# A change to a kernel

A Trainium2 kernel in Tile. Each change is traced through the code before it is run; then its result is given, and at the end why.

## The inputs

From the reference program:

~~~python
D_MODEL = 2048
BATCH = 1
SEQ = 256
DEPTH = 2
HEAD_DIM = 128
N_Q_HEADS = 12
N_KV_HEADS = 4
GROUP = N_Q_HEADS // N_KV_HEADS
N_MEM_HEADS = 4
MEM_LEN = 256
WINDOW = 128
SW_BLOCK = 128
MOBA_BLOCK = 256
MOBA_TOPK = 3
MOBA_Q_CHUNK = 16
D_FF = 4 * D_MODEL
N_A_LAYERS = DEPTH // 2
N_B_LAYERS = DEPTH - N_A_LAYERS
ALPHA = (2 * DEPTH) ** 0.25
BETA = (8 * DEPTH) ** -0.25
LN_EPS = 1e-5
NEG_INF = -1e30
Q_W = N_Q_HEADS * HEAD_DIM
KV_W = N_KV_HEADS * HEAD_DIM
MQ_W = N_MEM_HEADS * HEAD_DIM
MIX_W = Q_W + MQ_W
IN_A_W = Q_W + 2 * KV_W + MQ_W
kernel_name = "yoco_swa_sink_moba_memory_deepnorm"
_drawn_inputs = setup_inputs
def setup_inputs(seed: int = 0) -> dict:
    key = jax.random.key(seed)
    ks = jax.random.split(key, 12)
    nrm = jax.random.normal
    s = D_MODEL ** -0.5
    x = nrm(ks[0], (BATCH, SEQ, D_MODEL), jnp.float32)
    mem = nrm(ks[1], (BATCH, MEM_LEN, D_MODEL), jnp.float32)
    col_a = jnp.concatenate([jnp.ones((Q_W + KV_W,)), jnp.full((KV_W,), BETA),
                             jnp.ones((MQ_W,))]).astype(jnp.float32)
    w_in_a = nrm(ks[2], (N_A_LAYERS, D_MODEL, IN_A_W), jnp.float32) * s * col_a
    sinks_a = nrm(ks[3], (N_A_LAYERS, N_Q_HEADS), jnp.float32) * 0.5
    w_q_b = nrm(ks[4], (N_B_LAYERS, D_MODEL, MIX_W), jnp.float32) * s
    col_kv = jnp.concatenate([jnp.ones((KV_W,)), jnp.full((KV_W,), BETA)]).astype(jnp.float32)
    w_kv_shared = nrm(ks[5], (D_MODEL, 2 * KV_W), jnp.float32) * s * col_kv
    col_m = jnp.concatenate([jnp.ones((MQ_W,)), jnp.full((MQ_W,), BETA)]).astype(jnp.float32)
    w_mem_kv = nrm(ks[6], (DEPTH, D_MODEL, 2 * MQ_W), jnp.float32) * s * col_m
    w_o = nrm(ks[7], (DEPTH, MIX_W, D_MODEL), jnp.float32) * (MIX_W ** -0.5) * BETA
    w_up = nrm(ks[8], (DEPTH, D_MODEL, D_FF), jnp.float32) * s
    w_down = nrm(ks[9], (DEPTH, D_FF, D_MODEL), jnp.float32) * (D_FF ** -0.5) * BETA
    ln_g = 1.0 + 0.02 * nrm(ks[10], (DEPTH, 2, D_MODEL), jnp.float32)
    ln_b = 0.02 * nrm(ks[11], (DEPTH, 2, D_MODEL), jnp.float32)
    return {"x": x, "mem": mem, "w_in_a": w_in_a, "sinks_a": sinks_a, "w_q_b": w_q_b,
            "w_kv_shared": w_kv_shared, "w_mem_kv": w_mem_kv, "w_o": w_o,
            "w_up": w_up, "w_down": w_down, "ln_g": ln_g, "ln_b": ln_b}
def setup_inputs(seed=0):
    import zlib
    import numpy as np
    out = dict(_drawn_inputs(seed))
    spreads = {}
    factors = {'mem': 4.319, 'sinks_a': 8.0, 'w_mem_kv': 3.655}
    for name, (base, spread) in spreads.items():
        noise = np.random.default_rng([zlib.crc32(name.encode()), seed]).standard_normal(out[name].shape)
        drawn = base * np.exp(spread * noise) if base else spread * noise
        out[name] = __import__('jax').numpy.asarray(drawn.astype(out[name].dtype))
    for name, factor in factors.items():
        out[name] = (out[name] * factor).astype(out[name].dtype)
    return out
~~~

## The kernel

This version passes the check below.

~~~python
from contextlib import ExitStack
import concourse.bass as bass
import concourse.tile as tile
from concourse import mybir
from concourse.masks import make_identity
from concourse._compat import with_exitstack
F32 = mybir.dt.float32
F32R = mybir.dt.float32r
I32 = mybir.dt.int32
AF = mybir.ActivationFunctionType
ALU = mybir.AluOpType
AX = mybir.AxisListType
P = 128
D = 2048
T = 256
KT = D // P
NT = T // P
HEADS = 12
KVH = 4
GROUP = HEADS // KVH
MH = 4
FF = 4 * D
CH = 2048
LAYERS = 2
WINDOW = 128
ALPHA = float((2 * LAYERS) ** 0.25)
EPS = 1e-5
SCALE = float(P) ** -0.5
SLOPES = [2.0 ** (-8.0 * (i + 1) / HEADS) for i in range(HEADS)]
FAR = -1e33
NRAW = 4
NHI = 7
NLG = 3
HOLD = 13
HOLDF = 14
class Stages:
    def __init__(self):
        self.heads = []
    def add(self, gen):
        self.heads.append([gen, 0])
    def step(self, stage):
        for h in self.heads:
            if h[1] == stage:
                next(h[0])
                h[1] += 1
                break
    def hooks(self, k0, k1, k2):
        ready = {st: any(h[1] == st for h in self.heads) for st in range(3)}
        return {k: (lambda st=st: self.step(st)) for st, k in enumerate((k0, k1, k2)) if ready[st]}
    def tail(self):
        return {k: (lambda st=st: self.step(st)) for k, st in WTAIL}
WHOOKS = (10, 14, 4)
NWARM = 2
FILL = (10, 11, 12, 16)
WTAIL = ((1, 2), (2, 0), (3, 1), (5, 2), (7, 1), (9, 2))
@with_exitstack
def trunk(ctx: ExitStack, tc: tile.TileContext, a: dict, out: bass.AP):
    nc = tc.nc
    PS = bass.MemoryType.PSUM
    const = ctx.enter_context(tc.tile_pool(name="const", bufs=1))
    wp = ctx.enter_context(tc.tile_pool(name="wp", bufs=5))
    ap_ = ctx.enter_context(tc.tile_pool(name="act", bufs=1))
    sm = ctx.enter_context(tc.tile_pool(name="sm", bufs=4))
    ps_mm = ctx.enter_context(tc.tile_pool(name="ps_mm", bufs=4, space=PS))
    ps_at = ctx.enter_context(tc.tile_pool(name="ps_at", bufs=4, space=PS))
    ident = const.tile([P, P], F32, name="ident")
    make_identity(nc, ident)
    warm = ap_.tile([P, 512], F32, name="warm", tag="lg", bufs=NLG)
    nc.vector.memset(warm, 0.0)
    ps_warm = ps_at.tile([P, 512], F32, name="ps_warm", tag="at")
    for i in range(NWARM):
        nc.tensor.matmul(ps_warm, warm[:, :P], warm, start=True, stop=True)
    def split(hi, lo, src):
        nc.scalar.copy(hi, src)
        nc.vector.tensor_tensor(lo, src, hi.bitcast(F32), ALU.subtract)
    def weights(src, parts=1):
        raw = wp.tile([P, 2048], F32, name="raw", tag="raw", bufs=NRAW)
        n = 2048 // parts
        for c in range(0, 2048, n):
            nc.sync.dma_start(raw[:, c:c + n], src[:, c:c + n])
        halves = []
        n = min(n, 1024)
        for s in range(2):
            hi = wp.tile([P, 1024], F32R, name="whi", tag="whi", bufs=NHI)
            lo = wp.tile([P, 1024], F32R, name="wlo", tag="wlo", bufs=NHI)
            for c in range(0, 1024, n):
                split(hi[:, c:c + n], lo[:, c:c + n], raw[:, s * 1024 + c:s * 1024 + c + n])
            halves.append((hi, lo))
        return halves
    def new_acts(tag, nm):
        return [ap_.tile([P, 4, 2, T], F32R, name=f"{nm}{j}", tag=f"{tag}{j}") for j in range(KT // 4)]
    def load_act(src, x, j, parts=1):
        raw = wp.tile([P, 4, T], F32, name="raw_x", tag="raw", bufs=NRAW)
        n = 4 // parts
        for k in range(0, 4, n):
            nc.sync.dma_start(raw[:, k:k + n], src[:, 4 * j + k:4 * j + k + n])
            split(x[:, k:k + n, 0], x[:, k:k + n, 1], raw[:, k:k + n])
    def load_acts(src, tag, nm):
        xt = new_acts(tag, nm)
        for j2 in range(2):
            raw = wp.tile([P, 2, 4, T], F32, name="raw", tag="raw", bufs=NRAW)
            nc.sync.dma_start(raw, src[:, 8 * j2:8 * j2 + 8].rearrange("p (j k) t -> p j k t", j=2))
            for j in range(2):
                split(xt[2 * j2 + j][:, :, 0, :], xt[2 * j2 + j][:, :, 1, :], raw[:, j])
        return xt
    def nothing():
        pass
    def wform(src, xt, hooks={}):
        halves = weights(src)
        ps = ps_mm.tile([P, 2 * T], F32, name="ps_w", tag="mm")
        for k in range(KT):
            hooks.get(k, nothing)()
            hi, lo = halves[k // 8]
            kk = (k % 8) * P
            x = xt[k // 4][:, k % 4]
            nc.tensor.matmul(ps, hi[:, kk:kk + P], x.rearrange("p s t -> p (s t)"),
                             start=(k == 0), stop=False)
            nc.tensor.matmul(ps[:, :T], lo[:, kk:kk + P], x[:, 0], start=False, stop=(k == KT - 1))
        return ps
    def wform_sum(src, xt, dst, hooks={}):
        ps = wform(src, xt, hooks)
        sb = sm.tile([P, T], F32, name="sb", tag="sb", bufs=2)
        nc.scalar.copy(sb, ps[:, T:])
        nc.vector.tensor_tensor(dst, ps[:, :T], sb, ALU.add)
    def aform(srcs, xts, hold=0, hooks={}):
        ps = [ps_mm.tile([P, 512], F32, name="ps_a", tag="mm") for _ in range(NT)]
        n = len(srcs)
        def mms(t, k, hi, lo):
            xh = xts[k // 4][:, k % 4, 0, t * P:(t + 1) * P]
            xl = xts[k // 4][:, k % 4, 1, t * P:(t + 1) * P]
            st, en = k == 0, k == 4 * n - 1
            nc.tensor.matmul(ps[t], xh, hi, start=st, stop=False)
            nc.tensor.matmul(ps[t], xh, lo, start=False, stop=False)
            nc.tensor.matmul(ps[t], xl, hi, start=False, stop=en)
        late = []
        for i, src in enumerate(srcs):
            halves = weights(src)
            for q in range(4):
                hi, lo = halves[q // 2]
                c = slice((q % 2) * 512, (q % 2) * 512 + 512)
                args = (4 * i + q, hi[:, c], lo[:, c])
                hooks.get(4 * i + q, nothing)()
                mms(0, *args)
                if 4 * i + q >= 4 * n - hold:
                    late.append(args)
                else:
                    mms(1, *args)
        def finish():
            for args in late:
                mms(1, *args)
        return ps, finish
    def evict_v(ps, nm):
        v = ap_.tile([P, NT, 512], F32, name=nm, tag=nm)
        for t in range(NT):
            nc.scalar.copy(v[:, t], ps[t])
        return v
    def evict_mk(ps):
        mk = ap_.tile([P, MH, T], F32, name="mk", tag="mk")
        nat = [ap_.tile([P, 512], F32, name="mk_n", tag="lg", bufs=NLG) for _ in range(NT)]
        for t in range(NT):
            nc.scalar.copy(nat[t], ps[t])
        yield mk
        for t in range(NT):
            pt = ps_at.tile([P, 4, P], F32, name="pt_mk", tag="at")
            for m in range(MH):
                nc.tensor.transpose(pt[:, m], nat[t][:, m * P:(m + 1) * P], ident)
            nc.scalar.copy(mk[:, :, t * P:(t + 1) * P], pt)
        yield
    def head_out(ot, hd, lg, den, spans, v, vcol):
        rec = sm.tile([P, NT], F32, name="rec", tag="rec")
        nc.vector.reciprocal(rec, den)
        for t, (c0, n) in enumerate(spans):
            nc.vector.tensor_scalar(lg[:, c0:c0 + n], lg[:, c0:c0 + n], rec[:, t:t + 1], None, op0=ALU.mult)
        yield
        pt = ps_at.tile([P, 512], F32, name="pt", tag="at")
        pts = ap_.tile([P, 512], F32, name="pts", tag="pts", bufs=2)
        full = spans[0][1] == T
        dst = 0
        order = [(0, t) for t in range(NT)] + [(1, t) for t in range(NT) if full or t == 1]
        for s, t in order:
            c0 = spans[t][0] + s * P
            nc.tensor.transpose(pt[:, dst:dst + P], lg[:, c0:c0 + P], ident)
            dst += P
        nc.scalar.copy(pts[:, :dst], pt[:, :dst])
        yield
        po = ps_at.tile([P, 512], F32, name="po", tag="at")
        nc.tensor.matmul(po[:, :T], v[:, 0, vcol:vcol + P], pts[:, :T], start=True, stop=False)
        q0 = 0 if full else P
        nc.tensor.matmul(po[:, q0:T], v[:, 1, vcol:vcol + P], pts[:, T:dst], start=False, stop=True)
        o = ot[hd // 4]
        split(o[:, hd % 4, 0], o[:, hd % 4, 1], po[:, :T])
        yield
    def self_head(ot, hd, qt, kt, v, dist, use_sink):
        g = hd // GROUP
        ps = ps_at.tile([P, 512], F32, name="ps_s", tag="at")
        nc.tensor.matmul(ps[:, :P], qt[:, :P], kt[:, :P], start=True, stop=True)
        nc.tensor.matmul(ps[:, P:3 * P], qt[:, P:], kt, start=True, stop=True)
        lg = ap_.tile([P, 512], F32, name="lg", tag="lg", bufs=NLG)
        nc.vector.scalar_tensor_tensor(lg[:, :3 * P], dist, SLOPES[hd] / SCALE, ps[:, :3 * P],
                                       op0=ALU.mult, op1=ALU.add)
        spans = [(0, P), (P, T)]
        mx = sm.tile([P, NT], F32, name="mx", tag="mx")
        for t, (c0, n) in enumerate(spans):
            nc.vector.tensor_reduce(mx[:, t:t + 1], lg[:, c0:c0 + n], axis=AX.X, op=ALU.max)
        nm = sm.tile([P, NT], F32, name="nm", tag="nm")
        if use_sink:
            nc.vector.tensor_scalar(nm, mx, -SCALE, nsink[:, hd:hd + 1], op0=ALU.mult, op1=ALU.min)
        else:
            nc.vector.tensor_scalar(nm, mx, -SCALE, None, op0=ALU.mult)
        den = sm.tile([P, NT], F32, name="den", tag="den")
        for t, (c0, n) in enumerate(spans):
            nc.scalar.activation(lg[:, c0:c0 + n], lg[:, c0:c0 + n], AF.Exp, bias=nm[:, t:t + 1],
                                 scale=SCALE, accum_out=den[:, t:t + 1])
        if use_sink:
            es = sm.tile([P, NT], F32, name="es", tag="es")
            nc.scalar.activation(es, nm, AF.Exp, bias=sink[:, hd:hd + 1], scale=1.0)
            nc.vector.tensor_tensor(den, den, es, ALU.add)
        yield from head_out(ot, hd, lg, den, spans, v, g * P)
    def mem_head(ot, m, qt, mk, mv):
        ps = ps_at.tile([P, 512], F32, name="ps_m", tag="at")
        for t in range(NT):
            nc.tensor.matmul(ps[:, t * T:(t + 1) * T], qt[:, t * P:(t + 1) * P], mk, start=True, stop=True)
        mx = sm.tile([P, NT], F32, name="mx", tag="mx")
        nc.vector.tensor_reduce(mx, ps.rearrange("p (t s) -> p t s", t=NT), axis=AX.X, op=ALU.max)
        nm = sm.tile([P, NT], F32, name="nm", tag="nm")
        nc.vector.tensor_scalar(nm, mx, -SCALE, None, op0=ALU.mult)
        den = sm.tile([P, NT], F32, name="den", tag="den")
        lg = ap_.tile([P, 512], F32, name="lg", tag="lg", bufs=NLG)
        for t in range(NT):
            nc.scalar.activation(lg[:, t * T:(t + 1) * T], ps[:, t * T:(t + 1) * T], AF.Exp,
                                 bias=nm[:, t:t + 1], scale=SCALE, accum_out=den[:, t:t + 1])
        yield from head_out(ot, HEADS + m, lg, den, [(0, T), (T, T)], mv, m * P)
    def new_q():
        return ap_.tile([P, T], F32, name="qt", tag="qt", bufs=4)
    def ln_rows(li, places):
        rows = []
        for src, parts in zip((a["ln_g"], a["ln_b"]), places):
            pieces = []
            for pool, tag, bufs, n in parts:
                r = pool.tile([P, n], F32, name="ln_row", tag=tag, bufs=bufs)
                nc.sync.dma_start(r, bass.AP(tensor=src.tensor, offset=src.offset + li * D + 512 * len(pieces),
                                             ap=[[0, P], [1, n]]))
                pieces += [r[:, c:c + 512] for c in range(0, n, 512)]
            rows.append(pieces)
        return list(zip(*rows))
    def ln_stat(stats):
        mv = sm.tile([P, 2], F32, name="mvar", tag="mvar")
        nc.vector.bn_aggr(mv, stats)
        v = sm.tile([P, 1], F32, name="v", tag="v")
        nc.vector.tensor_scalar(v, mv[:, 1:2], EPS, None, op0=ALU.add)
        y = sm.tile([P, 1], F32, name="y", tag="y")
        nc.vector.tensor_scalar(y.bitcast(I32), v.bitcast(I32), -0.5, 1597463007.0,
                                op0=ALU.mult, op1=ALU.add)
        w = sm.tile([P, 1], F32, name="w", tag="w")
        nc.gpsimd.tensor_scalar(w, v, -0.5, None, op0=ALU.mult)
        u = sm.tile([P, 1], F32, name="u", tag="u")
        for _ in range(3):
            nc.gpsimd.tensor_scalar(u, y, y, w, op0=ALU.mult, op1=ALU.mult)
            nc.gpsimd.tensor_scalar(y, u, 1.5, y, op0=ALU.add, op1=ALU.mult)
        return mv[:, 0:1], y
    def ln_apply(ht, mean, rstd, rows, j):
        g, b = rows[j]
        c = slice(j * 512, (j + 1) * 512)
        nc.vector.scalar_tensor_tensor(ht[:, c], ht[:, c], mean, g, op0=ALU.subtract, op1=ALU.mult)
        nc.vector.scalar_tensor_tensor(ht[:, c], ht[:, c], rstd, b, op0=ALU.mult, op1=ALU.add)
    def transposed(src, xt, t, j):
        pt = ps_at.tile([P, 4, P], F32, name="pt_h", tag="at")
        for k in range(4):
            nc.tensor.transpose(pt[:, k], src[:, k * P:(k + 1) * P], ident)
        hi = xt[:, :, 0, t * P:(t + 1) * P]
        nc.scalar.copy(hi, pt)
        nc.vector.tensor_tensor(xt[:, :, 1, t * P:(t + 1) * P], pt, hi.bitcast(F32), ALU.subtract)
    def residual(h, ps, t, nb, first, stats):
        c = h[t][:, nb * 512:(nb + 1) * 512]
        nc.vector.scalar_tensor_tensor(c, c, ALPHA if first else 1.0, ps[t], op0=ALU.mult, op1=ALU.add)
        if stats is not None:
            nc.vector.bn_stats(stats[t][:, nb, :], c)
    def new_stats():
        return [sm.tile([P, 4, 6], F32, name=f"st{t}", tag=f"st{t}", bufs=2) for t in range(NT)]
    def act_tile(tag, nm, j):
        return ap_.tile([P, 4, 2, T], F32R, name=f"{nm}{j}", tag=f"{tag}{j}")
    def normed(h, st, li, ps, finish, first, filler):
        if filler:
            rows = ln_rows(li, [[(wp, "raw", NRAW, D)]] * 2)
        else:
            rows = ln_rows(li, [[(ap_, "mk", 1, 1024), (ap_, "mv", 1, 1024)],
                                [(ap_, "v", 1, 1024)] + [(ap_, "pts", 2, 512)] * 2])
        xt = []
        if filler:
            finish()
            for t in range(NT):
                residual(h, ps, t, 3, first, st)
                mean, rstd = ln_stat(st[t])
                for j in range(4):
                    ln_apply(h[t], mean, rstd, rows, j)
            done = 0
            for j, at in enumerate(FILL):
                for _ in range(done, at):
                    next(filler)
                done = at
                xt.append(act_tile("hT", "hT", j))
                for t in range(NT):
                    transposed(h[t][:, j * 512:(j + 1) * 512], xt[j], t, j)
            for _ in filler:
                pass
            return xt
        for j in range(4):
            xt.append(act_tile("hT", "hT", j))
        for t in range(NT):
            if t:
                finish()
            residual(h, ps, t, 3, first, st)
            mean, rstd = ln_stat(st[t])
            for j in range(4):
                ln_apply(h[t], mean, rstd, rows, j)
                transposed(h[t][:, j * 512:(j + 1) * 512], xt[j], t, j)
        return xt
    def relu2_t(ps, gt):
        sb = sm.tile([P, T], F32, name="sb", tag="sb", bufs=2)
        nc.scalar.copy(sb, ps[:, T:])
        u = sm.tile([P, T], F32, name="uu", tag="uu", bufs=2)
        nc.vector.tensor_tensor(u, ps[:, :T], sb, ALU.add)
        nc.vector.scalar_tensor_tensor(u, u, 0.0, u, op0=ALU.max, op1=ALU.mult)
        split(gt[:, 0], gt[:, 1], u)
    def mem_units(w, xt, out_ps, load=None):
        ps = [ps_mm.tile([P, 512], F32, name="ps_m", tag="mm") for _ in range(NT)]
        out_ps.extend(ps)
        for i in range(4):
            if load is not None:
                load_act(load, xt[i], i, 2 if i == 0 else 1)
            halves = weights(w[i], 1 if load is None else (4, 2, 2, 1)[i])
            for q in range(4):
                hi, lo = (x[:, (q % 2) * 512:(q % 2) * 512 + 512] for x in halves[q // 2])
                for t in range(NT):
                    xh, xl = (xt[i][:, q, s, t * P:(t + 1) * P] for s in range(2))
                    k = 4 * i + q
                    nc.tensor.matmul(ps[t], xh, hi, start=(k == 0), stop=False)
                    nc.tensor.matmul(ps[t], xh, lo, start=False, stop=False)
                    nc.tensor.matmul(ps[t], xl, hi, start=False, stop=(k == 15))
                yield
    def mem_v(l, xt, res, load=None):
        ps = []
        yield from mem_units([a["wmv"][l, i] for i in range(4)], xt, ps, load)
        res["mv"] = evict_v(ps, "mv")
    def mem_k(l, xt, res):
        ps = []
        yield from mem_units([a["wmk"][l, i] for i in range(4)], xt, ps)
        res["mk_rest"] = evict_mk(ps)
        res["mk"] = next(res["mk_rest"])
    memt = new_acts("og", "memt")
    mem = {}
    for _ in mem_v(0, memt, mem, a["memt"]):
        pass
    for _ in mem_k(0, memt, mem):
        pass
    dist_a = const.tile([P, 3 * P], F32, name="dist_a")
    dist_b = const.tile([P, 3 * P], F32, name="dist_b")
    iot = ap_.tile([P, 512], F32, name="iot", tag="lg", bufs=NLG)[:, :3 * P]
    msk = ap_.tile([P, 512], F32, name="msk", tag="lg", bufs=NLG)[:, :3 * P]
    for c0, n, base in ((0, P, 0), (P, T, -P)):
        nc.gpsimd.iota(iot[:, c0:c0 + n], pattern=[[1, n]], base=base, channel_multiplier=-1,
                       allow_small_or_imprecise_dtypes=True)
    nc.vector.tensor_scalar(msk, iot, 0.0, FAR, op0=ALU.is_gt, op1=ALU.mult)
    nc.vector.tensor_tensor(dist_b, iot, msk, ALU.add)
    nc.vector.tensor_scalar(msk, iot, float(-WINDOW), FAR, op0=ALU.is_le, op1=ALU.mult)
    nc.vector.tensor_tensor(dist_a, dist_b, msk, ALU.add)
    sink = const.tile([P, HEADS], F32, name="sink")
    s_ap = a["sinks"]
    nc.sync.dma_start(sink, bass.AP(tensor=s_ap.tensor, offset=s_ap.offset, ap=[[0, P], [1, HEADS]]))
    nsink = const.tile([P, HEADS], F32, name="nsink")
    nc.vector.tensor_scalar(nsink, sink, -1.0, None, op0=ALU.mult)
    hT = load_acts(a["xt"], "hT", "xT")
    h = []
    for l in range(LAYERS):
        more = l + 1 < LAYERS
        wq, wk, wv, wqm = (a[f"{n}{l}"] for n in ("wq", "wk", "wv", "wqm"))
        ps, _ = aform([wv[0, i] for i in range(4)], hT, hooks={6: lambda: next(mem["mk_rest"])})
        v = evict_v(ps, "v")
        ot = new_acts("og", "ot")
        pipe = Stages()
        kt = None
        for g in range(KVH):
            kt = ap_.tile([P, T], F32, name="kt", tag="kt", bufs=2)
            wform_sum(wk[g], hT, kt, pipe.hooks(*WHOOKS))
            for hd in range(g * GROUP, (g + 1) * GROUP):
                qt = new_q()
                wform_sum(wq[hd], hT, qt, pipe.hooks(*WHOOKS))
                pipe.add(self_head(ot, hd, qt, kt, v, dist_a if l == 0 else dist_b, l == 0))
        if l == 0:
            for t in range(NT):
                h.append(ap_.tile([P, D], F32, name=f"h{t}", tag=f"h{t}"))
                nc.sync.dma_start(h[t], a["x"][t * P:(t + 1) * P, :])
        for m in range(MH):
            qt = new_q()
            wform_sum(wqm[m], hT, qt, pipe.hooks(*WHOOKS))
            pipe.add(mem_head(ot, m, qt, mem["mk"][:, m], mem["mv"]))
        if more:
            memt = load_acts(a["memt"], "hT", "memt")
        st = new_stats()
        for nb in range(4):
            ps, fin = aform([a["wo"][l, nb, i] for i in range(4)], ot, hold=(0 if nb < 3 else 8 if more else HOLD),
                            hooks=pipe.tail() if nb == 0 else {})
            if nb < 3:
                for t in range(NT):
                    residual(h, ps, t, nb, True, st)
        hT = normed(h, st, 2 * l, ps, fin, True, mem_v(l + 1, memt, mem) if more else None)
        st = new_stats()
        for c in range(FF // CH):
            gt = new_acts("og", "gT")
            m0 = 0
            if c == 0 and not more:
                m0 = 4
                ps, fin = aform([a["wu1"][i] for i in range(4)], hT, hold=16)
                for t in range(NT):
                    if t:
                        fin()
                    u = ap_.tile([P, 512], F32, name="u_n", tag="lg", bufs=NLG)
                    nc.scalar.activation(u, ps[t], AF.Relu)
                    nc.vector.tensor_tensor(u, u, u, ALU.mult)
                    transposed(u, gt[0], t, 0)
            for m in range(m0, CH // P):
                ps = wform(a["wup"][l, c * (CH // P) + m], hT)
                relu2_t(ps, gt[m // 4][:, m % 4])
            last = c == FF // CH - 1
            if last and more:
                memt = load_acts(a["memt"], "hT", "memt")
            for nb in range(4):
                end = last and nb == 3
                ps, fin = aform([a["wdn"][l, nb, 4 * c + i] for i in range(4)], gt,
                                hold=(0 if not end else 8 if more else HOLDF))
                if not end:
                    for t in range(NT):
                        residual(h, ps, t, nb, c == 0, st if last else None)
        if more:
            hT = normed(h, st, 2 * l + 1, ps, fin, False, mem_k(l + 1, memt, mem))
    rows = ln_rows(2 * LAYERS - 1, [[(ap_, f"hT{i}", 1, D)] for i in range(2)])
    for t in range(NT):
        if t:
            fin()
        residual(h, ps, t, 3, False, st)
        mean, rstd = ln_stat(st[t])
        for j in range(4):
            ln_apply(h[t], mean, rstd, rows, j)
            nc.sync.dma_start(out[t * P:(t + 1) * P, j * 512:(j + 1) * 512], h[t][:, j * 512:(j + 1) * 512])
def kernel(**inputs):
    import numpy as np
    import concourse.bacc as bacc
    from concourse.bass_utils import run_bass_kernel_spmd as run
    def cols(w):
        k, n = w.shape
        return np.ascontiguousarray(
            w.reshape(k // P, P, n // P, P).transpose(2, 1, 0, 3)).reshape(n // P, P, -1)
    def rows(w):
        k, n = w.shape
        return np.ascontiguousarray(
            w.reshape(k // 512, 4, P, n // 512, 512).transpose(3, 0, 2, 1, 4)).reshape(n // 512, k // 512, P, -1)
    def act_t(x):
        return np.ascontiguousarray(x.T.reshape(KT, P, T).transpose(1, 0, 2))
    i = {k: np.asarray(v) for k, v in inputs.items()}
    wa, wb, wkv = i["w_in_a"][0], i["w_q_b"][0], i["w_kv_shared"]
    qw, kw = HEADS * P, KVH * P
    arrays = {
        "xt": act_t(i["x"][0]), "x": np.ascontiguousarray(i["x"][0]), "memt": act_t(i["mem"][0]),
        "sinks": np.ascontiguousarray(i["sinks_a"][0]),
        "wq0": cols(wa[:, :qw]), "wk0": cols(wa[:, qw:qw + kw]), "wv0": rows(wa[:, qw + kw:qw + 2 * kw]),
        "wqm0": cols(wa[:, qw + 2 * kw:]),
        "wq1": cols(wb[:, :qw]), "wqm1": cols(wb[:, qw:]), "wk1": cols(wkv[:, :kw]), "wv1": rows(wkv[:, kw:]),
        "wmk": np.stack([rows(w[:, :MH * P])[0] for w in i["w_mem_kv"]]),
        "wmv": np.stack([rows(w[:, MH * P:])[0] for w in i["w_mem_kv"]]),
        "wo": np.stack([rows(w) for w in i["w_o"]]),
        "wu1": rows(i["w_up"][1][:, :512])[0],
        "wup": np.stack([cols(w) for w in i["w_up"]]),
        "wdn": np.stack([rows(w) for w in i["w_down"]]),
        "ln_g": np.ascontiguousarray(i["ln_g"]), "ln_b": np.ascontiguousarray(i["ln_b"]),
    }
    nc = bacc.Bacc("TRN2", target_bir_lowering=False, num_devices=1)
    args = {k: nc.dram_tensor(f"in_{k}_dram", v.shape, mybir.dt.from_np(v.dtype), kind="ExternalInput").ap()
            for k, v in arrays.items()}
    out = nc.dram_tensor("out_0_dram", (T, D), F32, kind="ExternalOutput").ap()
    with tile.TileContext(nc) as tc:
        trunk(tc, args, out)
    r = run(nc, [{f"in_{k}_dram": v for k, v in arrays.items()}], core_ids=[0])
    return r.results[0]["out_0_dram"].reshape(1, T, D)
~~~

## The check

Each version is built for the chip and then run in the instruction-level simulator with its race detector on. The run must end, and the outputs must be finite and agree with the reference within bounds. A version can fail by a data race, a semaphore race, a deadlock, NaN or inf, wrong values, a read of memory that it has not written, or a refusal by the build. The simulator fills memory that was never written with NaN and refuses most reads of bytes that still belong to an earlier tile. Tile gives a tile its slot at its first write; tiles of one tag take their slots in the order in which the code first writes them, while other ready work may be reordered; a deadlock over slots is found when the kernel is built. The race detector takes semaphore waits and drains, with what follows from them, as order. Queue order serves between TensorE's matmuls and transposes, except in the row-tile case below; on another engine it does not order a compute instruction's write after an earlier compute instruction's read, whatever the distance. It also counts as data races, when nothing orders them, two engines on one PSUM bank and 32-partition quadrant, reads included; two matmuls from different row tiles of one tiling mode into one bank and quadrant; and two Pool instructions in which different Q7 cores both read or both write the same 16 partitions, the cores being counted from each operand's start partition. A wait on an engine's compute instruction covers its earlier compute instructions. Most reads of SBUF or PSUM bytes last written under another tensor's name are refused, padding included.

## Change 1, to the kernel above

~~~diff
--- before.py
+++ after.py
@@ -52,6 +52,7 @@
 WHOOKS = (10, 14, 4)
 NWARM = 2
 FILL = (10, 11, 12, 16)
+UHOOKS = (2, 5)
 WTAIL = ((1, 2), (2, 0), (3, 1), (5, 2), (7, 1), (9, 2))
 @with_exitstack
 def trunk(ctx: ExitStack, tc: tile.TileContext, a: dict, out: bass.AP):
@@ -315,13 +316,11 @@
                 ln_apply(h[t], mean, rstd, rows, j)
                 transposed(h[t][:, j * 512:(j + 1) * 512], xt[j], t, j)
         return xt
-    def relu2_t(ps, gt):
-        sb = sm.tile([P, T], F32, name="sb", tag="sb", bufs=2)
-        nc.scalar.copy(sb, ps[:, T:])
-        u = sm.tile([P, T], F32, name="uu", tag="uu", bufs=2)
-        nc.vector.tensor_tensor(u, ps[:, :T], sb, ALU.add)
-        nc.vector.scalar_tensor_tensor(u, u, 0.0, u, op0=ALU.max, op1=ALU.mult)
-        split(gt[:, 0], gt[:, 1], u)
+    def relu2(ps):
+        u = ap_.tile([P, 512], F32, name="u_n", tag="lg", bufs=NLG)
+        nc.scalar.activation(u, ps, AF.Relu)
+        nc.vector.tensor_tensor(u, u, u, ALU.mult)
+        return u
     def mem_units(w, xt, out_ps, load=None):
         ps = [ps_mm.tile([P, 512], F32, name="ps_m", tag="mm") for _ in range(NT)]
         out_ps.extend(ps)
@@ -407,27 +406,26 @@
         st = new_stats()
         for c in range(FF // CH):
             gt = new_acts("og", "gT")
-            m0 = 0
-            if c == 0 and not more:
-                m0 = 4
-                ps, fin = aform([a["wu1"][i] for i in range(4)], hT, hold=16)
-                for t in range(NT):
-                    if t:
-                        fin()
-                    u = ap_.tile([P, 512], F32, name="u_n", tag="lg", bufs=NLG)
-                    nc.scalar.activation(u, ps[t], AF.Relu)
-                    nc.vector.tensor_tensor(u, u, u, ALU.mult)
-                    transposed(u, gt[0], t, 0)
-            for m in range(m0, CH // P):
-                ps = wform(a["wup"][l, c * (CH // P) + m], hT)
-                relu2_t(ps, gt[m // 4][:, m % 4])
+            todo = {}
+            for nb in range(CH // 512):
+                split_t = c == 0 and nb == 0 and not more
+                ps, fin = aform([a["wup"][l, c * (CH // 512) + nb, i] for i in range(4)], hT,
+                                hold=(16 if split_t else 0), hooks=todo)
+                if split_t:
+                    u0 = relu2(ps[0])
+                    fin()
+                    us = [u0, relu2(ps[1])]
+                else:
+                    us = [relu2(ps[t]) for t in range(NT)]
+                todo = {UHOOKS[t]: (lambda u=us[t], g=gt[nb], t=t: transposed(u, g, t, 0)) for t in range(NT)}
             last = c == FF // CH - 1
             if last and more:
                 memt = load_acts(a["memt"], "hT", "memt")
             for nb in range(4):
                 end = last and nb == 3
                 ps, fin = aform([a["wdn"][l, nb, 4 * c + i] for i in range(4)], gt,
-                                hold=(0 if not end else 8 if more else HOLDF))
+                                hold=(0 if not end else 8 if more else HOLDF),
+                                hooks=(todo if nb == 0 else {}))
                 if not end:
                     for t in range(NT):
                         residual(h, ps, t, nb, c == 0, st if last else None)
@@ -468,8 +466,7 @@
         "wmk": np.stack([rows(w[:, :MH * P])[0] for w in i["w_mem_kv"]]),
         "wmv": np.stack([rows(w[:, MH * P:])[0] for w in i["w_mem_kv"]]),
         "wo": np.stack([rows(w) for w in i["w_o"]]),
-        "wu1": rows(i["w_up"][1][:, :512])[0],
-        "wup": np.stack([cols(w) for w in i["w_up"]]),
+        "wup": np.stack([rows(w) for w in i["w_up"]]),
         "wdn": np.stack([rows(w) for w in i["w_down"]]),
         "ln_g": np.ascontiguousarray(i["ln_g"]), "ln_b": np.ascontiguousarray(i["ln_b"]),
     }
~~~

### Trace

1. Hunks in diff order.
- `UHOOKS = (2, 5)`: k indices for two deferred calls.
- `relu2_t` goes (sm tags "sb" and "uu", reading a `[P, 2T]` bank). `relu2` comes: it reads one 512-column bank and writes `u` in tag "lg" (3 slots).
- Up-projection: `wform` over 16 column blocks becomes four `aform` calls per chunk, each with two "mm" banks; transposes into `gt[nb]` (tags og0..og3, banks of "at") are deferred through `todo`.
- The first `wdn` `aform` of each chunk gets `hooks=todo`.
- `arrays`: `wu1` dropped, `wup` laid out by `rows`.

2. Shapes of `wup`. `rows` on a 2048 x 8192 weight gives (8192/512, 2048/512, 128, 4*512) = (16, 4, 128, 2048), stacked over two layers to (2, 16, 4, 128, 2048). `a["wup"][l, c * (CH // 512) + nb, i]` has c up to 3, CH // 512 = 4 and nb up to 3, so the middle index ends at 15 and i at 3. Each source is [128, 2048], what `weights` loads. No remaining line names `wu1` or `relu2_t`, and `args` is built from `arrays`, so the dropped key leaves nothing dangling.

3. Does the contraction line up? Column (q*512 + n) of source i holds weight row i*512 + q*128 + p, column c*2048 + nb*512 + n. `aform` pairs it with `xts[k // 4][:, k % 4]`, k = 4i+q, which is row (4i+q)*128 + p of `hT`. They agree. The result `ps[t]` is token by 512 FF columns with start at k=0 and stop at k=15, each t in its own bank. Three products, xh·hi, xh·lo and xl·hi, replace the same three terms of `wform`.

4. Does the transposed result land where `wdn` expects it? `transposed(u, g, t, 0)` puts columns k*128..k*128+127 of `u` in `xt[:, k, :, t*P:(t+1)*P]`. `gt[nb][:, k]` therefore holds FF row c*2048 + nb*512 + k*128 + p. The old code placed block m in `gt[m // 4][:, m % 4]`, the same row. `a["wdn"][l, nb, 4 * c + i]` takes rows (4c+i)*512 onward with `gt[i]`. The index j is unused in `transposed`, so 0 is harmless. Values: relu(ps) squared equals max(u,0)*u.

5. Closures. In `lambda u=us[t], g=gt[nb], t=t:` all three are defaults, evaluated as the dict is built, so a later nb does not change them. `hooks.get(k, nothing)()` calls with no argument. `hooks=todo` passes the old dict before the rebinding.

6. Trips of one chunk. nb=0: `todo` is {}; u for t=0,1 is produced. nb=1: at k=2 t=0 goes into `gt[0]`, at k=5 t=1. nb=3 fills `gt[2]`. The first `wdn` call fills `gt[3]` at k=2 and k=5. Question: is any part of `gt` read before being written? `wdn` reads `gt[0]` from k=0, already complete; `gt[3]` is read at k=12..15, after `hooks.get(4 * i + q, nothing)()` for 5. Each `transposed` writes halves 0 and 1 over all four k for its t, and both t run, so all bytes of `gt[3]` are written by then. `todo` starts at {} at the next c, so no call is repeated or lost.

7. "lg", three slots. Per nb two tiles are first written; nb's pair takes two slots, the next nb's first `u` the third. The next nb's second `u` needs the release of the first, whose reader is the transpose at k=2 of an `aform` earlier in code than that `relu2`. No cycle. Other "lg" users: the head tiles end with `pipe.tail()`. `evict_mk` of `mem_k` takes two after the last `wdn` of layer 0, by which time the last pair was read in that chunk's `wdn` nb=0. The `u` tiles add no cross-layer hold.

8. Tags og0..og3, one slot each. At c=0 the old owner is `ot`; its last reads are in the nb=3 `wo` matmuls and `finish()`, inside `normed`, ahead. In layer 0 `memt` used as `mem_v`'s source carries tag hT, not og. At c=1..3 the old `gt` is read by all four `wdn` calls with hold 0, before the next chunk's first transpose.

9. hT with the moved work. In the last chunk of layer 0 `load_acts(a["memt"], "hT", "memt")` runs in code before the deferred `gt[3]` transposes. Do those read `hT`? Their inputs are `u` and `ident`; the up matmuls on `hT` are all emitted already, with no hold in layer 0. The splits into the new hT tiles wait only on earlier TensorE work and their DMA, so ScalarE copies queued behind them for `gt[3]` cannot close a loop.

10. PSUM. "mm" has four banks: nb's two are freed by `relu2`, nb+1 takes the other two. "at" has four, with one `pt` at a time per hook. Eight banks in all, unchanged. `pt` is read by ScalarE and then VectorE in `transposed`; the VectorE subtract reads `hi`, which the copy writes, so the two reads of the bank are ordered by data. `relu2` has a single PSUM reader.

11. hold=16 in layer 1, c=0, nb=0. Four sources make eight hi tiles against NHI = 7. With everything late, the eighth hi needs the first one's release, whose last reader `mms(1, 0)` is later in code than `mms(0, 14)`. A deadlock? The count exceeds the slots, but `mms(1, 0)` needs only the first hi and lo, the t=1 columns of `hT` and a bank for `ps[1]`, not the eighth hi, and other ready work may be moved ahead of a blocked matmul. It depends on nothing that waits for `mms(0, 14)`: `ps[1]` has a free bank since `wo`'s pair plus this pair make four. The old `wu1` call had the same eight tiles with `fin()` further away, behind four transposes; here only `u0 = relu2(ps[0])` stands between, on other engines. The dependencies leave a valid order.

12. After it, `u0` reads `ps[0]`, `fin()` closes `ps[1]` and `relu2(ps[1])` follows; `us` holds both in order t=0,1. The next `aform`'s hi tiles come after the eighth in tag order, released by earlier matmuls.

13. Operands. Relu from PSUM to SBUF, the in-place multiply and fp32 transposes with `ident` have legal memories: ScalarE may read PSUM, VectorE writes SBUF. GpSimd has none of it. SBUF space shrinks by the two "uu" tiles of 1 KiB.

14. Weighing. No fault was met. The riskiest new access is the `gt[3]` write inside the consuming `wdn` call, closed by hook 5 preceding k=12. The eight-on-seven slot count is next; ready matmuls of `fin()` resolve it. The forecast is a pass.

Verdict before the run: it passes the check (chance of passing: 88 in 100).

### Result

The version passed the check. It also gave the right result on a Trainium2 chip.

## Why change 1 passed

A near version was refused by the build:

~~~text
AssertionError: scalar_tensor_tensor: in0 and in1 cannot both be in PSUM; an instruction reads at most one non-scalar input from PSUM (copy one to SBUF first)
  line 477, in kernel: trunk(tc, args, out)
  line 418, in trunk: us = [relu2(ps[t]) for t in range(NT)]
  line 321, in relu2: nc.vector.scalar_tensor_tensor(u, ps, 0.0, ps, op0=ALU.max, op1=ALU.mult)
~~~

From that version to this one:

~~~diff
--- before.py
+++ after.py
@@ -319,5 +319,6 @@
     def relu2(ps):
         u = ap_.tile([P, 512], F32, name="u_n", tag="lg", bufs=NLG)
-        nc.vector.scalar_tensor_tensor(u, ps, 0.0, ps, op0=ALU.max, op1=ALU.mult)
+        nc.scalar.activation(u, ps, AF.Relu)
+        nc.vector.tensor_tensor(u, u, u, ALU.mult)
         return u
     def mem_units(w, xt, out_ps, load=None):
~~~

The easiest place to break is how `relu2` squares a value that starts in PSUM. `nc.scalar.activation(u, ps, AF.Relu)` reads the bank once and writes `u`, an SBUF tile of tag "lg". `nc.vector.tensor_tensor(u, u, u, ALU.mult)` then takes both its inputs from SBUF.

The near version put `ps` in both tensor places of one `scalar_tensor_tensor`. The build refused it: "in0 and in1 cannot both be in PSUM; an instruction reads at most one non-scalar input from PSUM". That rule comes from the message. The Trainium skill's PSUM page gives the same limit, adding that the chip reads the second such input as zeros and reports no error. The near version on a chip: not run.

The other risk is the deferred transposes. The last pair runs inside the first `wdn` call at k=2 and k=5, and `gt[3]` is first read at k=12. `lambda u=us[t], g=gt[nb], t=t:` fixes each call's tiles. With `hold=16`, eight hi tiles meet seven slots, but the t=1 matmuls on the first hi do not depend on the eighth, so a valid order exists, as the finished build shows.

The trace in hindsight. Steps 6 and 11 carry the forecast: `gt[3]` is written at k=2 and k=5 and read from k=12, and the eight hi tiles on seven slots have a valid order. The result settles the doubt in step 11. That step names the wrong last reader: a hi tile of 1024 columns serves two k, so the first hi is last read by `mms(1, 1)`, not `mms(1, 0)`; both are ready without the eighth hi, so its conclusion stands.

Step 1 is false in part: "`wform` over 16 column blocks" does not hold for layer 1 at c=0, where `m0 = 4` left 12 blocks to `wform` and `wu1` went through one `aform`.

Step 13 finds the memories legal for "the in-place multiply", and step 10 counts "a single PSUM reader", but neither states the limit of one PSUM tensor input per VectorE instruction, on which the near version failed. No step rested on left-out lines.

To carry over. When a change moves an elementwise step to work straight on a matmul's bank, count the tensor inputs that each VectorE instruction takes from PSUM: one at most, so squaring there on VectorE needs an SBUF copy first.
